# A change to a kernel

A Trainium2 kernel in Tile. Each change is traced through the code before it is run; then its result is given, and at the end why.

## The inputs

From the reference program:

~~~python
D_MODEL = 1024
BATCH = 1
SEQ = 1024
DEPTH = 2
N_MIXERS = 2
EXPAND = 2
D_INNER = EXPAND * D_MODEL
A_CHUNK = 128
A_GROUPS = 8
A_GROUP_DIM = D_INNER // A_GROUPS
B_HEADDIM = 64
B_HEADS = D_INNER // B_HEADDIM
B_GROUPS = 8
B_HEADS_PER_GROUP = B_HEADS // B_GROUPS
B_STATE = 128
B_CONV = 4
B_CHUNK = 128
B_GN = B_GROUPS * B_STATE
B_CONV_DIM = D_INNER + 2 * B_GN
B_IN_DIM = D_INNER + B_CONV_DIM + B_HEADS
N_A_LAYERS = (DEPTH + 1) // N_MIXERS
N_B_LAYERS = DEPTH // N_MIXERS
NORM_EPS = 1e-6
LN_EPS = 1e-5
kernel_name = "hybrid_sgu_ssd_interleaved"
_drawn_inputs = setup_inputs
def setup_inputs(seed: int = 0) -> dict:
    key = jax.random.key(seed)
    ks = jax.random.split(key, 20)
    f32 = jnp.float32
    nA, nB = N_A_LAYERS, N_B_LAYERS
    x = jax.random.normal(ks[0], (BATCH, SEQ, D_MODEL), f32)
    norm_w = 1.0 + 0.02 * jax.random.normal(ks[1], (DEPTH, D_MODEL), f32)
    final_norm_w = 1.0 + 0.02 * jax.random.normal(ks[2], (D_MODEL,), f32)
    a_w_in = jax.random.normal(ks[3], (nA, D_MODEL, 3 * D_INNER), f32) * D_MODEL ** -0.5
    a_ln_w = 1.0 + 0.02 * jax.random.normal(ks[4], (nA, D_INNER), f32)
    a_ln_b = 0.02 * jax.random.normal(ks[5], (nA, D_INNER), f32)
    a_w_s = jax.random.normal(ks[6], (nA, A_GROUPS, A_CHUNK, A_CHUNK), f32) * A_CHUNK ** -0.5
    a_b_s = 1.0 + 0.1 * jax.random.normal(ks[7], (nA, A_GROUPS, A_CHUNK), f32)
    a_w_out = jax.random.normal(ks[8], (nA, D_INNER, D_MODEL), f32) * D_INNER ** -0.5
    b_w_in = jax.random.normal(ks[9], (nB, D_MODEL, B_IN_DIM), f32) * D_MODEL ** -0.5
    b_conv_w = jax.random.normal(ks[10], (nB, B_CONV, B_CONV_DIM), f32) * B_CONV ** -0.5
    b_conv_b = 0.02 * jax.random.normal(ks[11], (nB, B_CONV_DIM), f32)
    dt0 = jnp.exp(jax.random.uniform(ks[12], (nB, B_HEADS), f32, np.log(1e-3), np.log(1e-1)))
    b_dt_bias = dt0 + jnp.log(-jnp.expm1(-dt0))
    b_a_log = jnp.log(jax.random.uniform(ks[13], (nB, B_HEADS), f32, 1.0, 16.0))
    b_d_skip = 1.0 + 0.1 * jax.random.normal(ks[14], (nB, B_HEADS), f32)
    b_norm_w = 1.0 + 0.02 * jax.random.normal(ks[15], (nB, D_INNER), f32)
    b_w_out = jax.random.normal(ks[16], (nB, D_INNER, D_MODEL), f32) * D_INNER ** -0.5
    return {"x": x, "norm_w": norm_w, "final_norm_w": final_norm_w,
            "a_w_in": a_w_in, "a_ln_w": a_ln_w, "a_ln_b": a_ln_b, "a_w_s": a_w_s, "a_b_s": a_b_s,
            "a_w_out": a_w_out,
            "b_w_in": b_w_in, "b_conv_w": b_conv_w, "b_conv_b": b_conv_b, "b_dt_bias": b_dt_bias,
            "b_a_log": b_a_log, "b_d_skip": b_d_skip, "b_norm_w": b_norm_w, "b_w_out": b_w_out}
def setup_inputs(seed=0):
    import zlib
    import numpy as np
    out = dict(_drawn_inputs(seed))
    spreads = {}
    factors = {'final_norm_w': 2.783,
     'a_ln_w': 7.191,
     'a_ln_b': 6.761,
     'b_conv_b': 3.19,
     'b_norm_w': 4.342}
    for name, (base, spread) in spreads.items():
        noise = np.random.default_rng([zlib.crc32(name.encode()), seed]).standard_normal(out[name].shape)
        drawn = base * np.exp(spread * noise) if base else spread * noise
        out[name] = __import__('jax').numpy.asarray(drawn.astype(out[name].dtype))
    for name, factor in factors.items():
        out[name] = (out[name] * factor).astype(out[name].dtype)
    return out
~~~

## The kernel

This version passes the check below. Parts that the changes do not touch are left out, as marked.

~~~python
from contextlib import ExitStack, nullcontext
import concourse.bass as bass
import concourse.tile as tile
from concourse import mybir
from concourse.masks import make_identity
from concourse._compat import with_exitstack
F32 = mybir.dt.float32
F32R = mybir.dt.float32r
AF = mybir.ActivationFunctionType
ALU = mybir.AluOpType
PSUM = bass.MemoryType.PSUM
DRAM = bass.MemoryType.DRAM
P = 128
T = 1024
D = 1024
DI = 2048
NT = T // P
KD = D // P
KI = DI // P
G = 8
NH = 32
NORM_EPS = 1e-6
LN_EPS = 1e-5
# ... lines 24 to 46 left out
):
# ... lines 48 to 52 left out
    cst = ctx.enter_context(tc.tile_pool(name="cst", bufs=1))
    sb = ctx.enter_context(tc.tile_pool(name="sb", bufs=1))
    psum = ExitStack()
    ctx.enter_context(psum)
    ps = [psum.enter_context(tc.tile_pool(name="ps", bufs=1, space=PSUM))]
    dr = ctx.enter_context(tc.tile_pool(name="dr", bufs=1, space=DRAM))
    def s8(shape, name, dt=F32):
        return sb.tile(shape, dt, name=name, tag="s8", bufs=16)
    def q4(shape, name):
        return sb.tile(shape, F32, name=name, tag="q4", bufs=6)
    def k2(shape, name, dt=F32):
        return sb.tile(shape, dt, name=name, tag="k2", bufs=3)
    def k1(shape, name):
        return sb.tile(shape, F32, name=name, tag="k1", bufs=3)
    def tiny(shape, name):
        return sb.tile(shape, F32, name=name, tag="tiny", bufs=8)
    def wr(shape, name="wr"):
        return sb.tile(shape, F32, name=name, tag="wr", bufs=4)
    def wh(shape):
        return sb.tile(shape, F32R, name="wh", tag="wh", bufs=3)
    def wl(shape):
        return sb.tile(shape, F32R, name="wl", tag="wl", bufs=3)
    def acc(name):
        return ps[0].tile([P, 512], F32, name=name, tag="acc", bufs=2 * ACC2)
    def acc2(name):
        return ps[0].tile([P, 2, 512], F32, name=name, tag="acc2", bufs=ACC2)
    def sm(name):
        return ps[0].tile([P, 512], F32, name=name, tag="sm", bufs=8 - 2 * ACC2)
    def new_psum(name):
        psum.close()
        ps[0] = psum.enter_context(tc.tile_pool(name=name, bufs=1, space=PSUM))
    def split(hi, lo, src, eng=None):
        nc.scalar.copy(out=hi, in_=src)
        return (eng or nc.vector).tensor_tensor(out=lo, in0=src, in1=hi.bitcast(F32), op=ALU.subtract)
    def load_w(srcs, kt, name):
        n = sum(s.shape[1] for s in srcs)
        raw = wr([P, kt, n])
        o = 0
        for s in srcs:
            w = s.shape[1]
            nc.sync.dma_start(out=raw[:, :, o:o + w], in_=s.rearrange("(k p) n -> p k n", p=P))
            o += w
        hi, lo = wh([P, kt, n]), wl([P, kt, n])
        split(hi, lo, raw)
        return hi, lo
    def mm3(o, l, r, start, stop, more=False):
        kw = dict(skip_group_check=more)
        nc.tensor.matmul(out=o, lhsT=l[0], rhs=r[0], start=start, stop=False, **kw)
        nc.tensor.matmul(out=o, lhsT=l[0], rhs=r[1], start=False, stop=False, **kw)
        nc.tensor.matmul(out=o, lhsT=l[1], rhs=r[0], start=False, stop=stop, **kw)
    def rsqrt_a(v, n, rows=P):
        r = tiny([P, 8], "rr")[:rows, :n]
        nc.gpsimd.tensor_tensor(r, v, mhalf[:rows, :n], ALU.pow)
        return r
    def rsqrt_b(dst, v, r, n, rows=P):
        u = tiny([P, 8], "ru")[:rows, :n]
        if n == 1:
            nc.vector.scalar_tensor_tensor(u, r, v, r, ALU.mult, ALU.mult)
        else:
            nc.vector.tensor_tensor(u, r, r, ALU.mult)
            nc.vector.tensor_tensor(u, u, v, ALU.mult)
        nc.vector.tensor_scalar(u, u, -0.5, 1.5, ALU.mult, ALU.add)
        nc.vector.tensor_tensor(dst, r, u, ALU.mult)
    def rsqrt(dst, src, scale, eps, n, rows=P):
        v = tiny([P, 8], "rv")[:rows, :n]
        nc.vector.tensor_scalar(v, src, scale, eps, ALU.mult, ALU.add)
        rsqrt_b(dst, v, rsqrt_a(v, n, rows), n, rows)
    ident = cst.tile([P, P], F32, name="ident")
    make_identity(nc, ident)
    ones = cst.tile([P, P], F32, name="ones")
    nc.vector.memset(ones, 1.0)
    mask = cst.tile([P, P], F32, name="mask")
    nc.gpsimd.affine_select(out=mask, in_=ones, pattern=[[1, P]], compare_op=ALU.is_ge,
                            fill=0.0, base=0, channel_multiplier=-1)
    mhalf = cst.tile([P, 8], F32, name="mhalf")
    nc.vector.memset(mhalf, -0.5)
    def new_H(names):
        return {n: (s8([P, 4, 512], "hh", F32R), s8([P, 4, 512], "hl", F32R)) for n in names}
    nwb = [k2([P, 512], "nwb") for _ in range(2)]
    xr = x.rearrange("(c p) d -> c p d", p=P)
    HS = new_H(("A11", "A12", "A22", "S1", "S2", "S3", "S4"))
    class Block:
        def __init__(self, H, W, token_major, done, eng=nc.vector, cols=256):
            self.H, self.W, self.token_major, self.done, self.eng = H, W, token_major, done, eng
            self.cols, self.units = cols, 2 if token_major else cols // P
            self.b, self.Y, self.acc, self.u, self.wide, self.t2 = {}, {}, {}, {}, False, None
        def load(self, kh, j):
            r = wr([P, 4, self.cols])
            nc.sync.dma_start(out=r, in_=self.W(kh, j).rearrange("(k p) n -> p k n", p=P))
            self.b[kh, j] = r
        def sums(self):
            if self.t2 is None:
                b, TT = self.b, self.eng.tensor_tensor
                if self.wide:
                    t12 = s8([P, 2, 4, 256], "t12")
                    self.t1, self.t2 = t12[:, 0], t12[:, 1]
                else:
                    self.t1, self.t2 = q4([P, 4, self.cols], "t1"), q4([P, 4, self.cols], "t2")
                TT(out=self.t1, in0=b[0, 1], in1=b[0, 0], op=ALU.subtract)
                TT(out=self.t2, in0=b[1, 1], in1=self.t1, op=ALU.subtract)
        def prep(self, n, lo=None):
# ... lines 154 to 158 left out
            if n == 7:
                TT(out=b[0, 1], in0=b[1, 1], in1=b[0, 1], op=ALU.subtract)
            src = {1: b[0, 0], 2: b[1, 0], 4: b[1, 0], 7: b[0, 1], 3: b[1, 1]}.get(n)
            if src is None:
                src = self.t1 if n == 5 else self.t2
# ... lines 164 to 166 left out
        def mm(self, n, i, post=True, halves=(0, 1)):
            Xh, Xl = self.H[("A11", "A12", "S4", "A22", "S1", "S2", "S3")[n - 1]]
            Y = self.Y[n]
            on = {6: 1, 7: 1, 3: 5}.get(n, n)
            if n == 4 and 7 in self.acc:
                on = 1
# ... lines 173 to 177 left out
            if self.token_major:
                for j in halves:
                    s = slice((2 * i + j) * P, (2 * i + j + 1) * P)
                    for k in range(4):
                        mm3(o[:, j * 256:(j + 1) * 256], [Xh[:, k, s], Xl[:, k, s]], [y_[:, k, :] for y_ in Y],
                            k == 0 and j == 0 and not more, k == 3, more or j == 1)
            else:
                m = slice(i * P, (i + 1) * P)
                for k in range(4):
                    mm3(o, [y_[:, k, m] for y_ in Y], [Xh[:, k, :], Xl[:, k, :]],
                        k == 0 and not more, k == 3, more)
            if post:
# ... lines 190 to 206 left out
        def run(self, order=(1, 2, 6, 7, 4, 5, 3), between=None):
            if not self.b:
                for kh, j in ((0, 0), (1, 0), (0, 1), (1, 1)):
                    self.load(kh, j)
            for n in order:
                if n not in self.Y:
                    self.prep(n)
                for i in range(self.units):
                    self.mm(n, i)
                if n == 6 and between is not None:
                    between()
    v_d = [dr.tile([P, NT, 256], F32, name=f"v_d{g}") for g in range(G)]
    stats = cst.tile([P, NT, G, 6], F32, name="stats")
# ... lines 220 to 233 left out
        def W(kh, j):
            c = 2 * DI + (2 * gp + j) * 256
            return a_w_in[kh * 512:(kh + 1) * 512, c:c + 256]
        return Block(HS, W, True, done)
    prow, prow2 = k1([P, P], "prow"), k1([P, P], "prow2")
    def head():
        blk = v_block(0)
        V, S, G = nc.vector, nc.scalar, nc.gpsimd
        TTv, TTg = V.tensor_tensor, G.tensor_tensor
        rows, F, TP, ss, rs = {}, {}, {}, {}, {}
        def load_x(t, dst):
            nc.sync.dma_start(out=dst, in_=xr[t])
            rows[t] = dst
            F[t] = dst.rearrange("p (h k t) -> p h k t", h=2, k=4)
        def sq(t):
            if t % 2 == 0:
                ss[t] = tiny([P, 8], "ss")
            junk = HS["S4"][t // 2 % 2][:, t % 2 * 2:t % 2 * 2 + 2].rearrange("p a b -> p (a b)")
            S.activation(junk, rows[t], AF.Square, accum_out=ss[t // 2 * 2][:, t % 2:t % 2 + 1])
        def rs_a(t):
            v = ss[t][:, 0:2]
            V.tensor_scalar(v, v, 1.0 / D, NORM_EPS, ALU.mult, ALU.add)
            ss[t + 1] = rsqrt_a(v, 2)
        def rs_b(t):
            r = tiny([P, 8], "rs")
            rsqrt_b(r[:, 0:2], ss[t][:, 0:2], ss[t + 1], 2)
            rs[t], rs[t + 1] = r[:, 0:1], r[:, 1:2]
        def norm(t):
            for kh in (0, 1) if t < 4 else (1, 0):
                xh = rows[t][:, kh * 512:(kh + 1) * 512]
                V.scalar_tensor_tensor(xh, xh, rs[t], nwb[kh], ALU.mult, ALU.mult)
        def tr(t):
            tp = [(sm if t in (0, 3, 5, 7) else acc)("tp") for _ in range(2)]
            for kh in (0, 1) if t < 4 else (1, 0):
                for k in range(4):
                    nc.tensor.transpose(out=tp[kh][:, k * P:(k + 1) * P],
                                        in_=rows[t][:, (kh * 4 + k) * P:(kh * 4 + k + 1) * P], identity=ident)
            TP[t] = [a.rearrange("p (k t) -> p k t", k=4) for a in tp]
        def part(name, t):
            sl = slice(t % 4 * P, (t % 4 + 1) * P)
            return [m[:, :, sl] for m in HS[name]]
        def hi(name, t, src):
            S.copy(out=part(name, t)[0], in_=src)
        def lo(name, t, src):
            h_, l_ = part(name, t)
            TTv(out=l_, in0=src, in1=h_.bitcast(F32), op=ALU.subtract)
        def copy(t, kh):
            S.copy(out=F[t][:, kh], in_=TP[t][kh])
        def yhi(n, src, eng=S.copy):
            blk.Y[n] = (wh([P, 4, 256]), wl([P, 4, 256]))
            eng(out=blk.Y[n][0], in_=src)
        def ylo(n, src, eng=TTv):
            eng(out=blk.Y[n][1], in0=src, in1=blk.Y[n][0].bitcast(F32), op=ALU.subtract)
        def again(t):
            h_, l_ = part("A12", t)
            TTg(out=F[t][:, 1], in0=h_.bitcast(F32), in1=l_.bitcast(F32), op=ALU.add)
        def s3(t):
            TTg(out=F[t - 4][:, 0], in0=F[t - 4][:, 0], in1=F[t][:, 0], op=ALU.subtract)
        def s1(t, eng):
            eng(out=F[t][:, 0], in0=F[t][:, 0], in1=F[t][:, 1], op=ALU.add)
        def s2(t):
            TTv(out=F[t][:, 1], in0=F[t][:, 1], in1=F[t - 4][:, 0], op=ALU.subtract)
        def s4(t, eng=TTg):
            eng(out=F[t - 4][:, 1], in0=F[t - 4][:, 1], in1=F[t][:, 1], op=ALU.subtract)
# ... lines 298 to 307 left out
        for kh, j in ((0, 0), (1, 0), (0, 1), (1, 1)):
# ... lines 309 to 386 left out
        for kh, j in ((0, 0), (1, 0), (0, 1), (1, 1)):
# ... lines 388 to 410 left out
    par = cst.tile([P, 208], F32, name="par")
# ... lines 412 to 417 left out
    for gp in range(G // 2):
# ... lines 419 to 422 left out
        if gp == 1:
# ... lines 424 to 429 left out
            wcT_d = dr.tile([P, G, P], F32, name="wcT_d")
            addb_d = dr.tile([P, G, 2, P], F32, name="addb_d")
# ... lines 432 to 447 left out
    mv = cst.tile([P, NT, 2], F32, name="mv")
    for t in range(NT):
        nc.vector.bn_aggr(out=mv[:, t, :], in_=stats[:, t])
    vr = cst.tile([P, NT], F32, name="vr")
    rsqrt(vr, mv[:, :, 1], 1.0, LN_EPS, NT)
    y_d = []
    for g in range(G):
        v = s8([P, NT, 256], "v")
        nc.sync.dma_start(out=v, in_=v_d[g])
        mw = sb.tile([P, 3, P], F32, name="mw", tag="mw", bufs=1)
        nc.sync.dma_start(out=mw[:, 0, :], in_=wcT_d[:, g, :])
        nc.sync.dma_start(out=mw[:, 1:3, :], in_=addb_d[:, g])
        def normalize():
            for t in range(NT):
                nc.vector.tensor_scalar(v[:, t, :], v[:, t, :], mv[:, t, 0:1], vr[:, t:t + 1],
                                        ALU.subtract, ALU.mult)
        y = s8([P, 2, T], "y")
        def done_zu(name, i, a, b):
            th, j = int(name[1]) - 1, int(name[2]) - 1
            ym = y[:, i, th * 512:(th + 1) * 512]
            TT = nc.vector.tensor_tensor
            if j == 0:
                if b is not None:
                    TT(out=ym, in0=a, in1=b, op=ALU.add)
                    a = ym
                nc.scalar.activation(ym, a, AF.Silu)
            else:
                TT(out=b, in0=a, in1=b, op=ALU.add)
                TT(out=ym, in0=b, in1=ym, op=ALU.mult)
        Block(HS, lambda kh, j: a_w_in[kh * 512:(kh + 1) * 512, j * DI + g * 256:j * DI + (g + 1) * 256],
              False, done_zu).run(between=normalize)
        for m in range(2):
            c = g * 2 + m
            for th in range(2):
                mx = sm("mx")
                for q in range(4):
                    nc.tensor.matmul(out=mx[:, q * P:(q + 1) * P], lhsT=v[:, th * 4 + q, m * P:(m + 1) * P],
                                     rhs=mw[:, 0, :], start=True, stop=True)
                tmp = k2([P, 4, P], "mxs")
                nc.vector.scalar_tensor_tensor(
                    tmp, mx.rearrange("p (a b) -> p a b", a=4), lnw(c),
                    mw[:, 1 + m, :].unsqueeze(1).broadcast_to([P, 4, P]), ALU.mult, ALU.add)
                yv = y[:, m, th * 512:(th + 1) * 512].rearrange("p (a b) -> p a b", a=4)
                nc.vector.tensor_tensor(out=yv, in0=tmp, in1=yv, op=ALU.mult)
        yd = dr.tile([P, 2, T], F32, name=f"y_d{g}")
        y_d.append(yd)
        nc.gpsimd.dma_start(out=yd, in_=y)
    class Out:
        ORDER = (1, 7, 2, 6, 4, 5, 3)
        def __init__(self, src, w, scale, res, accs, keep, ran, pool=()):
            self.src, self.w, self.scale, self.res, self.accs, self.keep = src, w, scale, res, accs, keep
            self.ran, self.had, self.late = ran, set(), []
            self.A, self.B, self.ops, self.acc, self.u, self.ss, self.guess = {}, {}, {}, {}, {}, {}, {}
            self.Y3, self.pool = [], pool
        def half(self, th, nb):
            return self.u[{(0, 0): "u1", (0, 1): "u2", (1, 0): "c21", (1, 1): "u3"}[th, nb]]
        def row(self, th, tt, nb):
            return self.half(th, nb)[tt]
        def load_a(self, i, kh, c):
            if c % 2 == 0:
                self.A[i, kh, c // 2] = s8([P, 4, 512], "ya")
            raw = self.a(i, kh, c)
            g = 4 * kh + c
            src = self.src[g][:, :, i * 512:(i + 1) * 512]
            if self.scale is None:
                nc.sync.dma_start(out=raw, in_=src)
            else:
                self.scale(raw, src, g, i)
        def load_b(self, kh, nb, q):
            t = self.B[kh, nb, q] = s8([P, 4, 512], "wb")
            r = kh * 1024 + q * 512
            nc.sync.dma_start(out=t, in_=self.w[r:r + 512, nb * 512:(nb + 1) * 512].rearrange("(k p) n -> p k n", p=P))
        def a(self, i, kh, c):
            return self.A[i, kh, c // 2][:, 2 * (c % 2):2 * (c % 2) + 2, :]
        def b(self, kh, nb, c):
            return self.B[kh, nb, c // 2][:, 2 * (c % 2):2 * (c % 2) + 2, :]
        def prep(self, n, c):
            if (n, c) in self.ops:
                return
            self.fetch(n, c)
            A, B = self.a, self.b
            (i, j), (k, l) = {1: ((0, 0), (0, 0)), 7: ((0, 0), (0, 1)), 2: ((0, 1), (1, 0)),
                              6: ((0, 0), (0, 0)), 4: ((1, 1), (1, 0)), 5: ((1, 0), (0, 0))}[n]
            x, y = A(i, j, c), B(k, l, c)
            xh, xl = (sb.tile([P, 2, 512], F32R, name=m, tag="wr", bufs=4) for m in ("xh", "xl"))
            yh, yl = wh([P, 2, 512]), wl([P, 2, 512])
            split(xh, xl, x)
            split(yh, yl, y, nc.gpsimd if n in self.pool else None)
            self.ops[n, c] = (xh, xl), (yh, yl)
            TT = nc.gpsimd.tensor_tensor
            if n == 1:
                TT(out=x, in0=x, in1=A(1, 0, c), op=ALU.subtract)
                TT(out=B(0, 1, c), in0=B(1, 1, c), in1=B(0, 1, c), op=ALU.subtract)
            elif n == 7:
                TT(out=B(0, 0, c), in0=y, in1=B(0, 0, c), op=ALU.add)
        def sums(self, n, c):
            A, B, TT = self.a, self.b, nc.gpsimd.tensor_tensor
            if n == 2:
                TT(out=A(0, 0, c), in0=A(1, 1, c), in1=A(0, 0, c), op=ALU.subtract)
            elif n == 6:
                TT(out=B(1, 0, c), in0=B(1, 0, c), in1=B(0, 0, c), op=ALU.subtract)
                TT(out=A(0, 1, c), in0=A(0, 1, c), in1=A(0, 0, c), op=ALU.subtract)
            elif n == 4:
                TT(out=B(0, 0, c), in0=B(1, 1, c), in1=B(0, 0, c), op=ALU.subtract)
                TT(out=A(1, 0, c), in0=A(1, 0, c), in1=A(1, 1, c), op=ALU.add)
        def fetch(self, n, c):
            need = {1: (("a", 0, 0), ("b", 0, 0), ("a", 1, 0), ("b", 0, 1), ("b", 1, 1)),
                    2: (("a", 0, 1), ("b", 1, 0)), 22: (("a", 1, 1),), 4: (("b", 1, 1),)}.get(n, ())
            for kind, i, k in need:
                if kind == "a":
                    if (i, k, c) not in self.had:
                        self.load_a(i, k, c)
                        self.had.add((i, k, c))
                elif c % 2 == 0 and ((i, k, c // 2) not in self.B or (n == 4 and not self.keep)):
                    self.load_b(i, k, c // 2)
        def product(self, n, hook=None):
            if n in (1, 2, 5):
                self.acc[n] = self.accs(n)
            if n == 4:
                t = s8([P, 4, 512], "u")
                self.u["c21"] = [t[:, k, :] for k in range(4)]
                for i in range(4):
                    nc.sync.dma_start(out=t[:, i, :], in_=self.res(4 + i, 0))
            o = self.acc[n] = self.acc[{7: 1, 6: 1, 4: 1, 3: 5}.get(n, n)]
            more = n not in (1, 2, 5)
            seq = [(m, c) for m in self.ORDER[:6] for c in range(4)]
            for c in range(4):
                self.prep(n, c)
                at = seq.index((n, c)) + 1
                if at < len(seq) and seq[at][0] in self.ran:
                    self.prep(*seq[at])
                self.flush()
                if hook is not None:
                    hook(n, c)
                X, Y = self.ops.pop((n, c))
                for i in range(4):
                    for k in range(2):
                        mm3(o[i], [m[:, k, i * P:(i + 1) * P] for m in X], [m[:, k, :] for m in Y],
                            not more and c == 0 and k == 0, c == 3 and k == 1, more)
                    if c == 3 and i:
                        self.post(n, i - 1)
                    if c == 3 and i == 3:
                        self.post(n, i)
                    if n == 2 and i == 0:
                        self.add_res(0, c, 0, nc.gpsimd)
                    if n == 4 and i == 3:
                        self.add_res(0, c, 1, nc.vector)
                        self.add_res(1, c, 1, nc.vector)
                    yield
        def prep_last(self, c):
            if c % 2 == 0:
                self.Y3.append((s8([P, 4, 512], "yh", F32R), s8([P, 4, 512], "yl", F32R)))
            s_ = slice(2 * (c % 2), 2 * (c % 2) + 2)
            split(self.Y3[-1][0][:, s_], self.Y3[-1][1][:, s_], self.b(1, 1, c))
        def prep_unit(self, i, eng=None):
            h_, l_ = wh([P, 8, P]), wl([P, 8, P])
            for q in range(2):
                s_ = slice(4 * q, 4 * q + 4)
                split(h_[:, s_], l_[:, s_], self.A[0, 1, q][:, :, i * P:(i + 1) * P], eng)
            self.ops[3, i] = h_, l_
        def last_mm(self, i):
            o = self.acc[3] = self.acc[5]
            Yh, Yl = zip(*self.Y3)
            if (3, i) not in self.ops:
                self.prep_unit(i)
            X = self.ops.pop((3, i))
            for k in range(8):
                mm3(o[i], [m[:, k, :] for m in X], [m[k // 4][:, k % 4, :] for m in (Yh, Yl)],
                    False, k == 7, True)
        def post(self, n, i):
            u, a = self.u, self.acc[n][i]
            if i == 0 and n in (1, 7):
                t = s8([P, 4, 512], "u")
                u["u1" if n == 1 else "u2"] = [t[:, k, :] for k in range(4)]
            if i % 2 == 0 and n == 6:
                t = q4([P, 2, 512], "u")
                u.setdefault("u3", []).extend([t[:, 0, :], t[:, 1, :]])
            if n == 1:
                nc.scalar.copy(out=u["u1"][i], in_=a)
            elif n == 7:
                nc.vector.tensor_tensor(out=u["u2"][i], in0=u["u1"][i], in1=a, op=ALU.subtract)
            elif n == 6:
                nc.scalar.copy(out=u["u3"][i], in_=a)
                self.soon(n, i, lambda: nc.vector.tensor_tensor(out=u["u2"][i], in0=u["u3"][i], in1=u["u2"][i],
                                                                op=ALU.add))
            if n in (2, 4, 5, 3):
                th, nb = {2: (0, 0), 4: (1, 0), 5: (1, 1), 3: (0, 1)}[n]
                r = self.row(th, i, nb)
                self.soon(n, i, lambda: nc.vector.tensor_tensor(out=r, in0=a, in1=r, op=ALU.add))
                self.soon(n, i + 1, lambda: self.square(th, i, nb))
        def flush(self):
            while self.late:
                self.late.pop(0)()
        def soon(self, n, i, f):
            if i < 3 or n in (5, 3):
                f()
            else:
                self.late.append(f)
        def add_res(self, th, i, nb, eng):
            t = k2([P, 512], "res")
            nc.sync.dma_start(out=t, in_=self.res(th * 4 + i, nb))
            r = self.row(th, i, nb)
            eng.tensor_tensor(out=r, in0=r, in1=t, op=ALU.add)
        def square(self, th, tt, nb):
            if (th, tt) not in self.ss:
                self.ss[th, tt] = stats[:, th * 4 + tt, int(self.keep), :]
            ss = self.ss[th, tt]
            junk = sb.tile([P, 512], mybir.dt.bfloat16, name="junk", tag="k1", bufs=3)
            nc.scalar.activation(junk, self.row(th, tt, nb), AF.Square, accum_out=ss[:, nb:nb + 1])
            if nb == 0:
                nc.vector.tensor_scalar(ss[:, 0:1], ss[:, 0:1], 1.0 / D, NORM_EPS, ALU.mult, ALU.add)
        def rstd_half(self, th):
            v = stats[:, th * 4:th * 4 + 4, int(self.keep), :]
            nc.vector.scalar_tensor_tensor(v[:, :, 2], v[:, :, 1], 1.0 / D, v[:, :, 0], ALU.mult, ALU.add)
            r = tiny([P, 8], "rh")[:, 0:4]
            rsqrt_b(r, v[:, :, 2], rsqrt_a(v[:, :, 2], 4), 4)
            return r
        def rstd_a(self, th, tt):
            ss = self.ss[th, tt]
            nc.vector.scalar_tensor_tensor(ss[:, 2:3], ss[:, 1:2], 1.0 / D, ss[:, 0:1], ALU.mult, ALU.add)
            self.guess[th, tt] = rsqrt_a(ss[:, 2:3], 1)
        def rstd_b(self, th, tt):
            ss = self.ss.pop((th, tt))
            rsqrt_b(ss[:, 3:4], ss[:, 2:3], self.guess.pop((th, tt)), 1)
            return ss[:, 3:4]
    h1_d = [dr.tile([P, D], F32, name=f"h1_d{t}") for t in range(NT)]
# ... lines 674 to 679 left out
    f01_d = dr.tile([P, 4, 512], F32, name="f01_d")
    def store_h1(th, tt, nb):
        nc.scalar.dma_start(out=h1_d[th * 4 + tt][:, nb * 512:(nb + 1) * 512], in_=ao.row(th, tt, nb))
    def hook_a(n, c):
        if n == 7:
            ao.fetch(2, c), ao.fetch(22, c)
        elif n in (2, 6, 4):
            ao.sums(n, c)
    for n in (1, 7, 2, 6, 4):
        for _ in ao.product(n, hook_a):
# ... lines 690 to 694 left out
    hv = cst.tile([P, 4], F32, name="hv")
# ... lines 696 to 698 left out
    dsk = cst.tile([P, 16], F32, name="dsk")
# ... lines 700 to 706 left out
    dtr = cst.tile([P, 256], F32, name="dtr")
    z_d = [dr.tile([P, 2, T], F32, name=f"z_d{g}") for g in range(G)]
    def z_block(b, eng=nc.vector):
        wide = 256 if b < 3 else 128
        def done(name, i, a, u):
            th, j = 2 - int(name[1]), int(name[2]) - 1
            zt = k2([P, 512], "zt")
            if u is not None:
                nc.vector.tensor_tensor(out=zt, in0=a, in1=u, op=ALU.add)
                a = zt
            nc.scalar.activation(zt, a, AF.Silu)
            g, m = (2 * b + j, i) if b < 3 else (6, j)
            nc.gpsimd.dma_start(out=z_d[g][:, m, th * 512:(th + 1) * 512], in_=zt)
        def W(kh, j):
            c = 512 * b + j * wide
            return b_w_in[kh * 512:(kh + 1) * 512, c:c + wide]
        return Block(H2, W, False, done, eng, wide)
    def dt_load():
        raw = wr([P, 8, 32])
        nc.sync.dma_start(out=raw, in_=b_w_in[:, c0:c0 + 32].rearrange("(k p) n -> p k n", p=P))
        hi, lo = (sb.tile([P, 8, 32], F32R, name="wdt", tag="k1", bufs=3) for _ in range(2))
        split(hi, lo, raw)
        return hi, lo
    def dt_mm(th, w):
        pd = sm("pd")
        for k in range(8):
            mm3(pd[0:32, :], [m[:, k, :] for m in w],
                [m[:, k % 4, :] for m in H2[f"A{2 - th}{k // 4 + 1}"]], k == 0, k == 7)
        for j in range(2):
            q = th * 2 + j
            nc.scalar.activation(dtr[q * 32:(q + 1) * 32, :], pd[0:32, j * 256:(j + 1) * 256], AF.Identity,
                                 bias=hv[0:32, 0:1])
# ... lines 739 to 744 left out
        def norm(th, tt, rs):
            row = nrm[th, tt] = q4([P, D], "nrm")
            for nb in (0, 1) if th else (1, 0):
                cl = slice(nb * 512, (nb + 1) * 512)
                V.scalar_tensor_tensor(row[:, cl], ao.row(th, tt, nb), rs, nwb[:, cl], ALU.mult, ALU.mult)
        def tr(th, tt):
            tp = [acc("tp") for _ in range(2)]
            for kh in (0, 1) if th else (1, 0):
                for k in range(4):
                    nc.tensor.transpose(out=tp[kh][:, k * P:(k + 1) * P],
                                        in_=nrm[th, tt][:, (kh * 4 + k) * P:(kh * 4 + k + 1) * P], identity=ident)
            TP[th, tt] = [a.rearrange("p (k t) -> p k t", k=4) for a in tp]
        def part(name, tt):
            return [m[:, :, tt * P:(tt + 1) * P] for m in H2[name]]
        def hi(name, tt, src):
            S.copy(out=part(name, tt)[0], in_=src)
        def lo(name, tt, src):
            h_, l_ = part(name, tt)
            TTv(out=l_, in0=src, in1=h_.bitcast(F32), op=ALU.subtract)
        def first(tt):
            if tt == 0:
                H2.update(new_H(("A11", "A12")))
            if tt % 2 == 0:
                st["f"] = s8([P, 2, 2, 4, P], "f")
            F[1, tt] = st["f"][:, tt % 2]
            for kh in range(2):
                hi(("A11", "A12")[kh], tt, TP[1, tt][kh])
                S.copy(out=F[1, tt][:, kh], in_=TP[1, tt][kh])
                lo(("A11", "A12")[kh], tt, TP[1, tt][kh])
        def second(tt):
            if tt == 0:
                H2.update(new_H(("A22", "S1", "S2", "S3", "S4")))
            f = F[0, tt] = nrm[0, tt].rearrange("p (h k t) -> p h k t", h=2, k=4)
            hi("A22", tt, TP[0, tt][1])
            for kh in (1, 0):
                S.copy(out=f[:, kh], in_=TP[0, tt][kh])
            lo("A22", tt, TP[0, tt][1])
            nc.scalar.dma_start(out=f01_d[:, :, tt * P:(tt + 1) * P], in_=f[:, 0])
        def s31(tt):
            S3[tt] = k2([P, 4, P], "s3")
            TTg(out=S3[tt], in0=F[1, tt][:, 0], in1=F[0, tt][:, 0], op=ALU.subtract)
            TTg(out=F[0, tt][:, 1], in0=F[0, tt][:, 0], in1=F[0, tt][:, 1], op=ALU.add)
        def s2(tt):
            f0 = F[1, tt][:, 0]
            TTv(out=f0, in0=F[0, tt][:, 1], in1=f0, op=ALU.subtract)
            hi("S2", tt, f0)
            lo("S2", tt, f0)
        def s4(tt):
            f1 = F[1, tt][:, 1]
            TTg(out=f1, in0=f1, in1=F[1, tt][:, 0], op=ALU.subtract)
        def both(name, tt, src):
            hi(name, tt, src)
            lo(name, tt, src)
        def rs(tt):
            return ao.rstd_b(0, tt)
        for n, _ in enumerate(ao.product(5)):
# ... lines 801 to 804 left out
        for kh, j in ((0, 0), (1, 0), (0, 1), (1, 1)):
# ... lines 806 to 879 left out
        for kh, j in ((0, 0), (1, 0), (0, 1), (1, 1)):
# ... lines 881 to 895 left out
        return wdt
    for c in range(4):
        ao.prep_last(c)
    zb[0].eng, zb[0].wide = nc.gpsimd, True
    with tc.manual_schedule():
        wdt = into_b()
    zb[1].run((2, 6, 7, 4, 5, 3))
    for b in range(2, 4):
        zb[b].run()
    raw = s8([P, 4, 512], "f01")
    nc.sync.dma_start(out=raw, in_=f01_d)
    H2.update(new_H(("A21",)))
    split(*H2["A21"], raw)
    dt_mm(0, wdt)
    new_psum("ps_b")
    dtw = s8([P, 6, 256], "dtw")
    e_, s_, s2, p_ = (dtw[:, i, :] for i in range(4))
    V = nc.vector
    V.scalar_tensor_tensor(e_, dtr, -1.0, dtr, ALU.mult, ALU.min)
    nc.scalar.activation(e_, e_, AF.Exp)
    V.tensor_scalar(s_, e_, 2.0, None, ALU.add)
    V.reciprocal(s_, s_)
    V.tensor_tensor(s_, s_, e_, ALU.mult)
    V.tensor_tensor(s2, s_, s_, ALU.mult)
    V.tensor_scalar(p_, s2, 1.0 / 17, None, ALU.mult)
    for k in range(7, 0, -1):
        V.scalar_tensor_tensor(p_, p_, 1.0 / (2 * k + 1), s2, ALU.add, ALU.mult)
    V.scalar_tensor_tensor(p_, p_, 1.0, s_, ALU.add, ALU.mult)
    V.tensor_scalar(s2, dtr, 0.0, None, ALU.max)
    dt = dtr
    V.scalar_tensor_tensor(dt, p_, 2.0, s2, ALU.mult, ALU.add)
    cs = dtw[:, 4, :]
    dA = dtw[:, 0, :]
    V.tensor_scalar(dA, dt, nA, None, ALU.mult)
    for j in range(2):
        V.tensor_tensor_scan(cs[:, j * P:(j + 1) * P], ones, dA[:, j * P:(j + 1) * P], 0.0, ALU.mult, ALU.add)
    ecs = dtw[:, 1, :]
    nc.scalar.activation(ecs, cs, AF.Exp)
    dte = dtw[:, 2, :]
    for j in range(2):
        V.tensor_scalar(dte[:, j * P:(j + 1) * P], cs[:, j * P:(j + 1) * P], cs[:, j * P + P - 1:j * P + P], -1.0,
                        ALU.subtract, ALU.mult)
    nc.scalar.activation(dte, dte, AF.Exp)
    cs_d = dr.tile([8, NH, P], F32, name="cs_d")
    ecs_d = dr.tile([8, NH, P], F32, name="ecs_d")
    dec_d = dr.tile([8, NH], F32, name="dec_d")
    for q in range(4):
        rs_ = slice(q * 32, (q + 1) * 32)
        for sc, src in ((cs_d, cs), (ecs_d, ecs)):
            nc.sync.dma_start(out=sc[2 * q:2 * q + 2].rearrange("c h l -> h c l"),
                              in_=src[rs_, :].rearrange("h (c l) -> h c l", c=2))
        for j in range(2):
            nc.sync.dma_start(out=dec_d[2 * q + j].rearrange("(h o) -> h o", o=1),
                              in_=ecs[rs_, j * P + P - 1:j * P + P])
    tk = s8([P, 2048], "tk")
    tok = tk[:, 0:768].rearrange("p (v c r) -> p v c r", v=3, c=2)
    decb = tk[:, 768:1024]
    for i, src in enumerate((dt, dte, cs)):
        tp = sm("tp")
        for j in range(2):
            nc.tensor.transpose(out=tp[:, j * P:(j + 1) * P], in_=src[:, j * P:(j + 1) * P], identity=ident)
        nc.scalar.copy(out=tok[:, i], in_=tp[:, 0:256].rearrange("p (c r) -> p c r", c=2))
    nc.sync.dma_start(out=decb, in_=dec_d.rearrange("c h -> (c h)").partition_broadcast(P))
    def tokc(v, c, g):
        q, j = c // 2, c % 2
        return tok[:, v, j, q * 32 + 4 * g:q * 32 + 4 * g + 4]
    def proj_steps(g, st):
        X = s8([P, 2, T], "X")
        BC = s8([P, 2, T], "BC")
        st.update(X=X, BC=BC)
        for kind, cols in (("x", (DI + g * 256, DI + g * 256 + 128)),
                           ("bc", (2 * DI + g * P, 2 * DI + 1024 + g * P))):
            def srcs(kh):
                r = slice(kh * 512, (kh + 1) * 512)
                if kind == "bc":
                    return [b_w_in[r, c:c + P] for c in cols]
                return [b_w_in[r, cols[0]:cols[0] + 256]]
            W = [load_w(srcs(kh), 4, "wb") for kh in range(2)]
            ab = [acc2("ab") for _ in range(2)]
            for kh in range(2):
                for m in range(2):
                    for th in range(2):
                        for k in range(4):
                            l = [w[:, k, m * P:(m + 1) * P] for w in W[kh]]
                            r = [h_[:, k, :] for h_ in H2[f"A{2 - th}{kh + 1}"]]
                            mm3(ab[m][:, th, :], l, r, kh == 0 and k == 0, kh == 1 and k == 3)
                        yield
            for m in range(2):
                a = ab[m].rearrange("p a b -> p (a b)")
                dst = (X if kind == "x" else BC)[:, m, :]
                ch = (cols[m] - DI) // P
                nc.scalar.activation(dst, a, AF.Identity, scale=convw(3, ch), bias=convb(ch))
                for s in range(1, 4):
                    V.scalar_tensor_tensor(dst[:, s:], a[:, :T - s], convw(3 - s, ch), dst[:, s:],
                                           ALU.mult, ALU.add)
        for t_ in (X, BC):
            nc.scalar.activation(t_, t_, AF.Silu)
    def z_last(Z):
        c = (G - 1) * 256
        W = [load_w([b_w_in[kh * 512:(kh + 1) * 512, c:c + 256]], 4, "wb") for kh in range(2)]
        for m in range(2):
            az = acc2("az")
            for kh in range(2):
                for th in range(2):
                    for k in range(4):
                        mm3(az[:, th, :], [w[:, k, m * P:(m + 1) * P] for w in W[kh]],
                            [h_[:, k, :] for h_ in H2[f"A{2 - th}{kh + 1}"]], kh == 0 and k == 0, kh == 1 and k == 3)
                    yield
            nc.scalar.activation(Z[:, m, :], az.rearrange("p a b -> p (a b)"), AF.Silu)
    gd, last_mul = [], [None]
    ss_d = dr.tile([G, T], F32, name="ss_d")
    rs_d = dr.tile([G, T], F32, name="rs_d")
    def ssd_steps(g, st):
        X, BC = st["X"], st["BC"]
        if g < G - 1:
            Z = s8([P, 2, T], "Z")
            nc.sync.dma_start(out=Z, in_=z_d[g])
        else:
            Z = st["Z"]
        E = s8([P, 2, 8, P], "E")
        for f in range(2):
            for pt in range(2):
                nc.sync.dma_start(out=E[f * 64:(f + 1) * 64, pt],
                                  in_=ecs_d[:, 4 * g + 2 * pt + f, :].partition_broadcast(64))
        work = {}
        state = [None]
        def stage_a(c):
            cl = slice(c * P, (c + 1) * P)
            w = q4([P, 1024], "cw")
            xdt = w[:, 0:256].rearrange("p (h d) -> p h d", h=4)
            xdw = w[:, 256:512].rearrange("p (h d) -> p h d", h=4)
            btok, cbm = w[:, 512:640], w[:, 640:768]
            if c % 2 == 0:
                csb = q4([P, 2, 4, P], "csb")
                nc.sync.dma_start(
                    out=csb.rearrange("p c h l -> p c (h l)"),
                    in_=cs_d[c:c + 2, 4 * g:4 * g + 4, :].rearrange("c h l -> c (h l)").partition_broadcast(P))
                work["csb"] = csb
            csb = work["csb"]
            tp = sm("tp")
            for i, src in enumerate((X[:, 0, cl], X[:, 1, cl], BC[:, 0, cl])):
                nc.tensor.transpose(out=tp[:, i * P:(i + 1) * P], in_=src, identity=ident)
            nc.tensor.matmul(out=tp[:, 384:512], lhsT=BC[:, 0, cl], rhs=BC[:, 1, cl], start=True, stop=True)
            V.tensor_tensor(out=xdt, in0=tp[:, 0:256].rearrange("p (h d) -> p h d", h=4),
                            in1=tokc(0, c, g).unsqueeze(2).broadcast_to([P, 4, 64]), op=ALU.mult)
            if c < 7:
                nc.gpsimd.tensor_tensor(out=xdw, in0=xdt,
                                        in1=tokc(1, c, g).unsqueeze(2).broadcast_to([P, 4, 64]), op=ALU.mult)
                nc.scalar.copy(out=btok, in_=tp[:, 256:384])
            V.tensor_tensor(out=cbm, in0=tp[:, 384:512], in1=mask, op=ALU.mult)
            wl = k2([P, 4, P], "wls")
            for j in range(4):
                nc.scalar.activation(wl[:, j, :], csb[:, c % 2, j, :], AF.Relu, scale=-1.0,
                                     bias=tokc(2, c, g)[:, j:j + 1])
            nc.scalar.activation(wl, wl, AF.Exp, scale=-1.0)
            V.tensor_tensor(out=wl, in0=wl, in1=cbm.unsqueeze(1).broadcast_to([P, 4, P]), op=ALU.mult)
            work[c] = (w, xdt, xdw, btok, wl)
        def stage_b(c):
            cl = slice(c * P, (c + 1) * P)
            w, xdt, xdw, btok, wl = work.pop(c)
            yy = sm("yy")
            for j in range(4):
                pt, f = j // 2, j % 2
                nc.tensor.matmul(out=yy[f * 64:(f + 1) * 64, pt * P:(pt + 1) * P], lhsT=xdt[:, j, :],
                                 rhs=wl[:, j, :], start=True, stop=True)
            if c > 0:
                for pt in range(2):
                    nc.tensor.matmul(out=yy[:, 256 + pt * P:384 + pt * P],
                                     lhsT=state[0][:, pt * P:(pt + 1) * P], rhs=BC[:, 1, cl],
                                     start=True, stop=True)
            if c < 7:
                sp = sm("sp")
                nc.tensor.matmul(out=sp[:, 0:256], lhsT=btok, rhs=xdw, start=True, stop=True)
                s_new = k1([P, 256], "state")
                if c == 0:
                    V.tensor_copy(out=s_new, in_=sp[:, 0:256])
                else:
                    db = decb[:, c * NH + 4 * g:c * NH + 4 * g + 4].unsqueeze(2).broadcast_to([P, 4, 64])
                    V.tensor_tensor(out=s_new.rearrange("p (h d) -> p h d", h=4),
                                    in0=state[0].rearrange("p (h d) -> p h d", h=4), in1=db, op=ALU.mult)
                    V.tensor_tensor(out=s_new, in0=sp[:, 0:256], in1=s_new, op=ALU.add)
                state[0] = s_new
            t2 = w[:, 768:1024].rearrange("p (m l) -> p m l", m=2)
            for pt in range(2):
                V.scalar_tensor_tensor(t2[:, pt, :], X[:, pt, cl], dsk[:, 2 * g + pt:2 * g + pt + 1],
                                       yy[:, pt * P:(pt + 1) * P], ALU.mult, ALU.add)
            if c > 0:
                t1 = k1([P, 2, P], "t1")
                V.tensor_tensor(out=t1, in0=yy[:, 256:512].rearrange("p (m l) -> p m l", m=2),
                                in1=E[:, :, c, :], op=ALU.mult)
                V.tensor_tensor(out=t2, in0=t2, in1=t1, op=ALU.add)
            last_mul[0] = V.tensor_tensor(out=Z[:, :, cl], in0=Z[:, :, cl], in1=t2, op=ALU.mult)
            return last_mul[0]
        stage_a(0)
        yield
        for c in range(8):
            if c < 7:
                stage_a(c + 1)
                yield
            last = stage_b(c)
            c0 = 5 if g < G - 1 else 0
            if g > 0 and c == c0:
                tail = group_rstd(g - 1, 0, T, last)
            if g > 0 and c == c0 + 1:
                tail(last)
            if g == G - 1 and c % 4 == 3:
                square_sums(Z, c // 4)
            if g == G - 1 and c == 3:
                half = group_rstd(g, 0, 512, last)
            if g == G - 1 and c == 4:
                half(last)
            yield
        if g == G - 1:
            gd.append(Z)
            return
        g_d = dr.tile([P, 2, T], F32, name=f"g_d{g}")
        gd.append(g_d)
        nc.gpsimd.dma_start(out=g_d, in_=Z)
        sq = [q4([P, T], "gsq") for _ in range(2)]
        for m in range(2):
            nc.scalar.activation(sq[m], Z[:, m, :], AF.Square)
        V.tensor_tensor(out=sq[0], in0=sq[0], in1=sq[1], op=ALU.add)
        sr = q4([1, T], "srow")
        for th in range(2):
            pr = sm("pr")
            nc.tensor.matmul(out=pr[0:1, :], lhsT=ones[:, 0:1], rhs=sq[0][:, th * 512:(th + 1) * 512],
                             start=True, stop=True)
            nc.scalar.copy(out=sr[:, th * 512:(th + 1) * 512], in_=pr[0:1, :])
        nc.gpsimd.dma_start(out=ss_d[g:g + 1, :], in_=sr)
        yield
    def square_sums(Z, th):
        sl = slice(th * 512, (th + 1) * 512)
        sq = q4([P, 2, 512], "gsq")
        nc.scalar.activation(sq, Z[:, :, sl], AF.Square)
        pr = sm("pr")
        for m in range(2):
            nc.tensor.matmul(out=pr[0:1, :], lhsT=ones[:, 0:1], rhs=sq[:, m, :], start=m == 0, stop=m == 1)
        sr = k2([1, 512], "srow")
        nc.scalar.copy(out=sr, in_=pr[0:1, :])
        nc.gpsimd.dma_start(out=ss_d[G - 1:G, sl], in_=sr)
    def group_rstd(g, t0, n, after):
        c = n // P
        sv = tiny([P, 8], "sv")
        nc.sync.dma_start(out=sv[:, 0:c], in_=ss_d[g, t0:t0 + n].rearrange("(p c) -> p c", c=c))
        behind = lambda i: nullcontext() if i is None else tc.issue_after(i.ins)
        with behind(after):
            nc.vector.tensor_scalar(sv[:, 0:c], sv[:, 0:c], 1.0 / 256, NORM_EPS, ALU.mult, ALU.add)
            r = rsqrt_a(sv[:, 0:c], c)
        def tail(after, queue=nc.gpsimd):
            rv = tiny([P, 8], "rvv")[:, 0:c]
            with behind(after):
                rsqrt_b(rv, sv[:, 0:c], r, c)
            queue.dma_start(out=rs_d[g, t0:t0 + n].rearrange("(p c) -> p c", c=c), in_=rv)
        return tail
    def interleave(a, na, b, nb):
        ia = 0
        for i in range(nb):
            next(b, None)
            while ia * nb < (i + 1) * na:
                next(a, None)
                ia += 1
        for _ in b:
            pass
        for _ in a:
            pass
    prev = None
    for g in range(G):
        st = {}
        pj = proj_steps(g, st)
        if prev is None:
            for _ in pj:
                pass
        else:
            interleave(ssd_steps(g - 1, prev), 18, pj, 16)
        prev = st
    rbs = {}
    def weights(g, th):
        if (g, th) not in rbs:
            n = min(2 - g % 2, G - 1 - g) or 1
            t = q4([P, 2, 512], "rb")
            nc.sync.dma_start(out=t[:, 0:n], in_=rs_d[g:g + n, th * 512:(th + 1) * 512].partition_broadcast(P))
            for k in range(n):
                rbs[g + k, th] = t[:, k]
        return rbs[g, th]
    def gscale(raw, src, g, th):
        rb = weights(g, th)
        if g < G - 1:
            nc.sync.dma_start(out=raw, in_=src)
            src = raw
        for m in range(2):
            V.scalar_tensor_tensor(raw[:, m, :], src[:, m, :], bnw(2 * g + m), rb, ALU.mult, ALU.mult)
    outr = out.rearrange("(c p) d -> c p d", p=P)
    def accs_b(n):
        if n == 1:
            return [t[:, i, :] for t in [acc2("bo") for _ in range(2)] for i in range(2)]
        if n == 2:
            t = acc2("bo")
            return [t[:, 0, :], t[:, 1, :], sm("bo"), sm("bo")]
        return [sm("bo"), sm("bo"), acc2("bo")[:, 0, :], acc2("bo")[:, 0, :]]
    bo = Out(gd, b_w_out, gscale, lambda t, nb: h1_d[t][:, nb * 512:(nb + 1) * 512], accs_b, False, (1, 7, 2),
             (7,))
    def finish_b(th, tt, rs):
        l, r = bo.row(th, tt, 0), bo.row(th, tt, 1)
        nc.scalar.activation(l, l, AF.Identity, scale=rs)
        nc.sync.dma_start(out=outr[th * 4 + tt][:, 0:512], in_=l)
        nc.vector.scalar_tensor_tensor(r, r, rs, fnwb[:, 512:], ALU.mult, ALU.mult)
        nc.sync.dma_start(out=outr[th * 4 + tt][:, 512:], in_=r)
    def weigh_left(th):
        for tt in range(4):
            r = bo.row(th, tt, 0)
            last = nc.vector.tensor_tensor(out=r, in0=r, in1=fnwb[:, 0:512], op=ALU.mult)
        return last
    def bo_first():
        yield from bo.product(1)
        for n, _ in enumerate(bo.product(7)):
            if n in (4, 8):
                bo.fetch(2, n // 4 - 1)
            yield
    prev["Z"] = s8([P, 2, T], "Z")
    zl = z_last(prev["Z"])
    last_ssd = ssd_steps(G - 1, prev)
    for _ in range(6):
        next(zl)
    next(last_ssd)
    for _ in zl:
        pass
    interleave(last_ssd, 17, bo_first(), 32)
    def into_end():
        def hook(n, c):
            if (n, c) == (2, 0):
                bo.fetch(2, 2)
                half = group_rstd(G - 1, 512, 512, None)
                bo.fetch(22, 0)
                half(None, nc.scalar)
            elif (n, c) == (2, 1):
                bo.fetch(2, 3), bo.fetch(22, 1)
                bo.sums(2, 0)
            elif (n, c) == (2, 2):
                bo.fetch(22, 2), bo.fetch(22, 3)
                bo.sums(2, 1)
            elif (n, c) == (2, 3):
                bo.sums(2, 2)
            elif n in (6, 4):
                if (n, c) == (6, 0):
                    bo.sums(2, 3)
                if n == 6 and c % 2:
                    bo.fetch(4, c - 1)
                bo.sums(n, c)
                if (n, c) == (6, 2):
                    weigh_left(0)
            elif n == 5:
                bo.prep_last(c)
                if c == 1:
                    weigh_left(1)
                if c == 3:
                    bo.prep_unit(0)
        bo.ran = Out.ORDER
        for n in (2, 6, 4, 5):
            for _ in bo.product(n, hook):
                pass
        bo.prep_unit(1)
        r1 = bo.rstd_half(1)
        for tt in range(4):
            bo.last_mm(tt)
            if 0 < tt < 3:
                bo.prep_unit(tt + 1)
            if tt:
                bo.post(3, tt - 1)
                bo.rstd_a(0, tt - 1)
            finish_b(1, tt, r1[:, tt:tt + 1])
            if tt:
                finish_b(0, tt - 1, bo.rstd_b(0, tt - 1))
        bo.post(3, 3)
        bo.rstd_a(0, 3)
        finish_b(0, 3, bo.rstd_b(0, 3))
    fnwb = q4([P, D], "fnwb")
    nc.sync.dma_start(out=fnwb, in_=final_norm_w.partition_broadcast(P))
    with tc.manual_schedule():
        into_end()
_INS = ['x', 'norm_w', 'final_norm_w', 'a_w_in', 'a_ln_w', 'a_ln_b', 'a_w_s', 'a_b_s', 'a_w_out', 'b_w_in',
        'b_conv_w', 'b_conv_b', 'b_dt_bias', 'b_a_log', 'b_d_skip', 'b_norm_w', 'b_w_out']
_OUTS = [((1, 1024, 1024), 'float32')]
def kernel(**inputs):
    import numpy as _np
    import concourse.bacc as _bacc
    import concourse.tile as _tile
    from concourse import mybir as _mybir
    from concourse.bass_utils import run_bass_kernel_spmd as _run
    nc = _bacc.Bacc("TRN2", target_bir_lowering=False, num_devices=1)
    arrays, args = {}, []
    for name in _INS:
        a = _np.ascontiguousarray(inputs[name])
        arrays[f"in_{name}_dram"] = a
        args.append(nc.dram_tensor(f"in_{name}_dram", a.shape, _mybir.dt.from_np(a.dtype), kind="ExternalInput").ap())
    for i, (shape, dtype) in enumerate(_OUTS):
        dt = _mybir.dt.from_np(_np.dtype(dtype))
        args.append(nc.dram_tensor(f"out_{i}_dram", shape, dt, kind="ExternalOutput").ap())
    with _tile.TileContext(nc) as tc:
        kernel_body(tc, *args)
    r = _run(nc, [arrays], core_ids=[0])
    got = tuple(r.results[0][f"out_{i}_dram"] for i in range(len(_OUTS)))
    return got[0]
~~~

## The check

Each version is built for the chip and then run in the instruction-level simulator with its race detector on. The run must end, and the outputs must be finite and agree with the reference within bounds. A version can fail by a data race, a semaphore race, a deadlock, NaN or inf, wrong values, a read of memory that it has not written, or a refusal by the build. The simulator fills memory that was never written with NaN and refuses most reads of bytes that still belong to an earlier tile. Tile gives a tile its slot at its first write; tiles of one tag take their slots in the order in which the code first writes them, while other ready work may be reordered; a deadlock over slots is found when the kernel is built.

## Change 1, to the kernel above

~~~diff
--- before.py
+++ after.py
@@ -552,7 +552,8 @@
                 TT(out=A(1, 0, c), in0=A(1, 0, c), in1=A(1, 1, c), op=ALU.add)
         def fetch(self, n, c):
             need = {1: (("a", 0, 0), ("b", 0, 0), ("a", 1, 0), ("b", 0, 1), ("b", 1, 1)),
-                    2: (("a", 0, 1), ("b", 1, 0)), 22: (("a", 1, 1),), 4: (("b", 1, 1),)}.get(n, ())
+                    2: (("a", 0, 1), ("b", 1, 0)), 22: (("a", 1, 1),),
+                    11: (("a", 0, 0), ("b", 0, 0), ("a", 1, 0)), 4: (("b", 1, 1),)}.get(n, ())
             for kind, i, k in need:
                 if kind == "a":
                     if (i, k, c) not in self.had:
@@ -1193,7 +1194,7 @@
             return [t[:, 0, :], t[:, 1, :], sm("bo"), sm("bo")]
         return [sm("bo"), sm("bo"), acc2("bo")[:, 0, :], acc2("bo")[:, 0, :]]
     bo = Out(gd, b_w_out, gscale, lambda t, nb: h1_d[t][:, nb * 512:(nb + 1) * 512], accs_b, False, (1, 7, 2),
-             (7,))
+             ())
     def finish_b(th, tt, rs):
         l, r = bo.row(th, tt, 0), bo.row(th, tt, 1)
         nc.scalar.activation(l, l, AF.Identity, scale=rs)
@@ -1211,15 +1212,20 @@
             if n in (4, 8):
                 bo.fetch(2, n // 4 - 1)
             yield
+    NZ = 4
     prev["Z"] = s8([P, 2, T], "Z")
     zl = z_last(prev["Z"])
     last_ssd = ssd_steps(G - 1, prev)
-    for _ in range(6):
+    for _ in range(NZ):
         next(zl)
-    next(last_ssd)
+    for c in range(2):
+        bo.fetch(11, c)
+    for _ in range(8 - NZ):
+        next(last_ssd)
+        next(zl)
     for _ in zl:
         pass
-    interleave(last_ssd, 17, bo_first(), 32)
+    interleave(last_ssd, 9 + NZ, bo_first(), 32)
     def into_end():
         def hook(n, c):
             if (n, c) == (2, 0):
~~~

### Trace

1. The diff, hunk by hunk.
 - `fetch`: adds key 11 with `("a",0,0)`, `("b",0,0)`, `("a",1,0)`. It touches s8 tiles `ya` and `wb`, q4 tile `rb`, and DRAM `rs_d`, `gd` and `b_w_out`.
 - `Out(...)`: `pool` goes from `(7,)` to `()`, which selects the engine of the `lo` subtraction of product 7.
 - Before `into_end`: `NZ = 4`; the six `next(zl)` become four; `bo.fetch(11, c)` is added for c = 0, 1; one `next(last_ssd)` becomes four pairs of `next(last_ssd)`, `next(zl)`; the interleave count goes from 17 to 13. It touches s8 `Z` and `E`, PSUM tags `acc2` and `sm`, q4, k2 and k1.

2. Key 11 in `fetch`. For c = 0, `load_a(0,0,0)` makes `A[0,0,0]`, `load_b(0,0,0)` makes `B[0,0,0]`, and `load_a(1,0,0)` makes `A[1,0,0]`: three s8 tiles. For c = 1, `if c % 2 == 0` is false in `load_a`, and the `elif c % 2 == 0` skips `load_b`, so only the second halves of the two `ya` tiles are written. Later `prep(1,0)` calls `fetch(1,0)`. The a entries are in `had`, and `(0,0,0)` is in `self.B`, so only `b(0,1)` and `b(1,1)` load. With c = 2 the normal path resumes. Nothing is loaded twice and nothing is missing.

3. Are the sources of the early `gscale` written? g is `4 * kh + c`, so 0 and 1. `weights(0, th)` has n = min(2, 7) = 2 and reads `rs_d[0:2]`. Row 0 is written by the `tail` in `ssd_steps(1)` and row 1 by the one in `ssd_steps(2)`, both traced long before. `gd[0]` and `gd[1]` are stored by `nc.gpsimd.dma_start(out=g_d, in_=Z)` in groups 0 and 1. Tile tracks these DRAM tiles, so the reads follow the writes. Two `rb` tiles from q4's six slots serve both c = 0 and c = 1 inside this fetch, and their last reads come there too.

4. `pool = ()`: `nc.gpsimd if n in self.pool else None` yields None, so `(eng or nc.vector)` is the Vector engine. Its operands are SBUF tiles, legal there, and the output is the same tile. This is an engine move only.

5. Slots of tag s8 (16). Does the early fetch overfill them? Live for `z_last` are A11, A12, A21 and A22, hi and lo: 8. `tk` holds `tok` and `decb`: 1. X and BC of group 7: 2. That is 11. First writes then come in the order `ya`, `wb`, `ya` (14), `E` at the first `next(last_ssd)` (15), and `Z` at its first Silu (16). Group 6's X, BC, Z and E must free first, and their last readers are all traced earlier, in `ssd_steps(6)`. The sum is exactly 16, so no tile waits on a later reader here. The next s8 tile, `wb` for `b(0,1)`, follows the end of `zl`, which frees the eight H2 tiles. No slot cycle appears.

6. Other tags in the new overlap. `z_last` takes two `wr`, `wh` and `wl` tiles in its `load_w` calls, and `fetch(11)` takes none. `az` lives in `acc2`, while `stage_a` and `stage_b` use `sm`; these are separate PSUM tiles, and two live tiles have separate banks. `ACC2` is not printed, but the steps of `ssd_steps` release each `sm` tile within the step. No obstacle is visible.

7. Order of `zl`. In `z_last` the `yield` sits in the `th` loop, so each m gives 4 yields and the total is 8. `nc.scalar.activation(Z[:, m, :], ...)` comes after the four yields of that m. So:
 - `next` 1 to 4: matmuls of m = 0.
 - `next` 5: Silu into `Z[:, 0, :]`, then the first matmuls of m = 1.
 - `next` 6 to 8: the rest of the m = 1 matmuls.
 - `next` 9: Silu into `Z[:, 1, :]`.

8. Order of `last_ssd`. `next` 1 is `stage_a(0)`. `next` 2 is `stage_a(1)` in the c = 0 trip. `next` 3 is `stage_b(0)`, followed by `group_rstd(6, 0, T, last)` because `c0` is 0 for g = 7. `next` 4 is `stage_a(2)`.

9. The new loop with NZ = 4 makes four trips:
 - trip 0: `stage_a(0)`, then zl 5 (Silu of half 0).
 - trip 1: `stage_a(1)`, then zl 6.
 - trip 2: `stage_b(0)`, then zl 7.
 - trip 3: `stage_a(2)`, then zl 8.
 
 Then `for _ in zl` runs zl 9, the Silu of half 1.

10. Does `stage_b(0)` need half 1 of Z? For g = 7, `Z = st["Z"]` is this same tile, `prev["Z"]`. The stage ends with `V.tensor_tensor(out=Z[:, :, cl], in0=Z[:, :, cl], in1=t2, op=ALU.mult)` with cl = 0:128. The middle index `:` covers m = 0 and m = 1. Half 0 was written in trip 0. `Z[:, 1, 0:128]` has no write traced before this instruction; its only producer, the Silu of zl 9, is traced afterwards.

11. Could Tile reorder the Silu in front? Tile derives dependencies from the order in which the code accesses a tile. Here the read and write of `Z[:, 1, 0:128]` come first and the Silu second, so the edge recorded is Silu after multiply. The wrong order is thus enforced. In the earlier text one `next(last_ssd)` ran only `stage_a(0)`, which does not touch Z, and `zl` was drained before `stage_b(0)`.

12. What the read meets. Z has its slot from trip 0's write of half 0. Half 1 of the 8 KiB tile still carries the bytes of the slot's previous s8 tile, since all 16 slots have been used many times. The simulator refuses such a read. Had it been let through, Silu would then overwrite the product, leaving `Z[:, 1, 0:128]` without its factor, hence wrong values for 128 tokens of 128 channels in group 7.

13. The interleave count. `ssd_steps(7)` yields 1 + 7·2 + 1 = 16 times, of which 4 are spent, leaving 12 plus the ending step. The argument is 9 + 4 = 13, and `interleave` drains both generators. It is consistent.

14. Forecast. The slot sum, the DRAM sources, the engine move and the counts hold. The deciding fault is certain on every schedule: `stage_b(0)` of the last group reads the second half of `Z` one block before the Silu that fills it. The expected first failure is a refused read of bytes that this tile has not written, ahead of the wrong values that would follow.

Verdict before the run: it reads memory that it has not written, or goes out of bounds (chance of passing: 3 in 100).

### Result

The version read memory that it had not written, or went out of bounds.

~~~text
RuntimeError: Attempt to read data for sbuf tensor Z_11000 (id: 1163) accessed memory that's potentially conflicting with
  - Z_10477 (line 60, id: 1114)
~~~

## Trying a fix

Step 10 found this fault. The refused read belongs to `Z_11000` (id 1163), the last group's `Z`; its unwritten half still holds bytes of `Z_10477` (id 1114), an earlier tile of that name. Only two steps of `last_ssd` may precede the drain of `zl`.

~~~diff
--- before.py
+++ after.py
@@ -1221,10 +1221,11 @@
     for c in range(2):
         bo.fetch(11, c)
-    for _ in range(8 - NZ):
-        next(last_ssd)
+    for n in range(8 - NZ):
+        if n % 2 == 0:
+            next(last_ssd)
         next(zl)
     for _ in zl:
         pass
-    interleave(last_ssd, 9 + NZ, bo_first(), 32)
+    interleave(last_ssd, 15, bo_first(), 32)
     def into_end():
         def hook(n, c):
~~~

Trips 0 and 2 run `stage_a(0)` and `stage_a(1)`, which leave `Z` alone; the drain then writes its second half before `stage_b(0)`. Fourteen yields and the ending step remain, hence 15. Two `wls` fit the three k2 slots, and `cw`, `csb` and `rb` fit the six of q4. Tag s8 stays within its 16 slots until the drain. The remaining risk is a slot or ordering fault behind the refused read; the build already got past a tighter order. Chance of passing: 88 in 100.

The patched version passed the check.

The run bears out that the write of `Z`'s second half had to come before `stage_b(0)`, and the slot, wait and count forecasts met no fault. The patched version was not run on a chip. It cures the fault but gives up `stage_b(0)` and `stage_a(2)` inside the loop; both now follow the drain. `NZ = 6` in the failing version would place the drain likewise, and its `9 + NZ` already gives 15; that form was not run. The new count 15 was not tested alone.

## Why change 1 failed

Tile orders accesses to a tile as the code traces them, so a producer traced after its consumer cannot be moved in front of it. The kernel before the change ran one `next(last_ssd)`, only `stage_a(0)`, and drained `zl` before any `stage_b`.

A chip would be harmed (not run): the Silu would overwrite the product, leaving 128 tokens of 128 channels without their factor.

The trace in hindsight. Steps 7 to 11 decided it, and they hold: they place the half 1 Silu at zl 9 and `stage_b(0)` at the third `next(last_ssd)`, with the code's own order making the late write binding.

Step 6 could not count the `acc2` and `sm` slots, since `ACC2` is not printed. Its other ground is in the printed code: `stage_a` reads its `tp`, and `stage_b` its `yy` and `sp`, for the last time within the step that writes them. The failing run reached a data read, so it got past the build, where a deadlock over slots would have shown. The patched version then passed with the early fetch and the engine move of product 7 in place. No second fault showed. The stale bytes in step 12 are confirmed as an older Z.

To carry over. When generator steps are re-interleaved, write out which `next` carries each write that sits after a `yield`, and compare its slice on every axis with the first consumer's slice. Here a consumer by token block met a producer that finished by channel half.
